# A change to a kernel

A Trainium2 kernel in Tile. Each change is traced through the code before it is run; then its result is given, and at the end why.

## The inputs

From the reference program:

~~~python
D_MODEL = 1024
BATCH = 1
SEQ = 512
DEPTH = 1
GRID_W = 64
HEAD_DIM = 64
N_Q_HEADS = 8
N_KV_HEADS = 2
GQA_GROUP = N_Q_HEADS // N_KV_HEADS
ATTN_W = N_Q_HEADS * HEAD_DIM
KV_W = N_KV_HEADS * HEAD_DIM
Q_BLOCK = 128
ROPE_THETA = 10000.0
SSD_HEAD_DIM = 64
SSD_HEADS = 8
SSD_W = SSD_HEADS * SSD_HEAD_DIM
SSD_GROUPS = 2
HEADS_PER_GROUP = SSD_HEADS // SSD_GROUPS
D_STATE = 64
D_CONV = 7
CONV_CH = SSD_W + 2 * SSD_GROUPS * D_STATE
CHUNK = 128
SPLIT_SIZES = (ATTN_W, KV_W, KV_W, SSD_W, CONV_CH, 2 * SSD_HEADS, 2 * D_MODEL)
IN_PROJ = sum(SPLIT_SIZES)
N_EXPERT_GROUPS = 4
EXPERTS_PER_GROUP = 4
N_EXPERTS = N_EXPERT_GROUPS * EXPERTS_PER_GROUP
TOP_K_IN_GROUP = 2
D_EXPERT = 512
EPS = 1e-6
kernel_name = "hybrid_gqa_ssd_hiermoe_block"
_drawn_inputs = setup_inputs
def setup_inputs(seed: int = 0) -> dict:
    key = jax.random.key(seed)
    ks = jax.random.split(key, 24)
    f32 = jnp.float32
    L = DEPTH
    def nrm(k, shape, fan_in):
        return jax.random.normal(k, shape, f32) * (fan_in ** -0.5)
    def gain(k, shape):
        return 1.0 + 0.02 * jax.random.normal(k, shape, f32)
    dt0 = jnp.exp(jax.random.uniform(ks[9], (L, 2, SSD_HEADS), f32, math.log(1e-3), math.log(1e-1)))
    dt_bias = dt0 + jnp.log(-jnp.expm1(-dt0))
    return {
        "x": jax.random.normal(ks[0], (BATCH, SEQ, D_MODEL), f32),
        "norm_mix_w": gain(ks[1], (L, D_MODEL)),
        "w_in": nrm(ks[2], (L, D_MODEL, IN_PROJ), D_MODEL),
        "b_gate": 0.02 * jax.random.normal(ks[3], (L, 2 * D_MODEL), f32),
        "q_norm_w": gain(ks[4], (L, HEAD_DIM)),
        "k_norm_w": gain(ks[5], (L, HEAD_DIM)),
        "w_attn_o": nrm(ks[6], (L, ATTN_W, D_MODEL), ATTN_W),
        "conv_w": nrm(ks[7], (L, D_CONV, CONV_CH), D_CONV),
        "conv_b": 0.02 * jax.random.normal(ks[8], (L, CONV_CH), f32),
        "dt_bias": dt_bias,
        "a_log": jnp.log(jax.random.uniform(ks[10], (L, 2, SSD_HEADS), f32, 1.0, 16.0)),
        "d_skip": 1.0 + 0.1 * jax.random.normal(ks[11], (L, SSD_HEADS), f32),
        "ssd_norm_w": gain(ks[12], (L, SSD_W)),
        "w_ssd_o": nrm(ks[13], (L, SSD_W, D_MODEL), SSD_W),
        "w_out": nrm(ks[14], (L, D_MODEL, D_MODEL), D_MODEL),
        "norm_ffn_w": gain(ks[15], (L, D_MODEL)),
        "w_router_group": nrm(ks[16], (L, D_MODEL, N_EXPERT_GROUPS), D_MODEL),
        "b_router_group": 0.01 * jax.random.normal(ks[17], (L, N_EXPERT_GROUPS), f32),
        "w_router_expert": nrm(ks[18], (L, D_MODEL, N_EXPERTS), D_MODEL),
        "b_router_expert": 0.01 * jax.random.normal(ks[19], (L, N_EXPERTS), f32),
        "w1": nrm(ks[20], (L, N_EXPERTS, D_MODEL, D_EXPERT), D_MODEL),
        "w3": nrm(ks[21], (L, N_EXPERTS, D_MODEL, D_EXPERT), D_MODEL),
        "w2": nrm(ks[22], (L, N_EXPERTS, D_EXPERT, D_MODEL), D_EXPERT),
    }
def setup_inputs(seed=0):
    import zlib
    import numpy as np
    out = dict(_drawn_inputs(seed))
    spreads = {}
    factors = {'b_gate': 4.849,
     'q_norm_w': 8.0,
     'k_norm_w': 8.0,
     'norm_ffn_w': 2.86,
     'b_router_group': 4.088,
     'b_router_expert': 8.0}
    for name, (base, spread) in spreads.items():
        noise = np.random.default_rng([zlib.crc32(name.encode()), seed]).standard_normal(out[name].shape)
        drawn = base * np.exp(spread * noise) if base else spread * noise
        out[name] = __import__('jax').numpy.asarray(drawn.astype(out[name].dtype))
    for name, factor in factors.items():
        out[name] = (out[name] * factor).astype(out[name].dtype)
    return out
~~~

## The kernel

This version passes the check below. Parts that the changes do not touch are left out, as marked.

~~~python
import math
from contextlib import ExitStack
import numpy as np
import concourse.bass as bass
import concourse.tile as tile
from concourse import mybir
from concourse._compat import with_exitstack
F32 = mybir.dt.float32
F32R = mybir.dt.float32r
BF16 = mybir.dt.bfloat16
I32 = mybir.dt.int32
AF = mybir.ActivationFunctionType
ALU = mybir.AluOpType
AX = mybir.AxisListType
PSUM = bass.MemoryType.PSUM
P = 128
S = 512
D = 1024
NT = S // P
KD = D // P
NH = 8
HD = 64
NE = 16
DE = 512
EPS = 1e-6
C_ID, C_TF, C_TB, C_TS, C_IO = 0, 128, 256, 384, 512
C_TOK = 640
C_TC = 644
C_COS = 652
C_SIN = C_COS + 256
C_N = C_SIN + 256
NB_RAW, NB_WHL = 3, 2
NA8, NA4, NA2 = 4, 8, 9
NE4, NE4B, NE4C = 16, 8, 1
NG, AHEAD = 3,2
HP = 100000
SK = (1, 2, 3, 4, 6, 7, 3)
SB = 4
ORD = "z0 z1 x4 x5 z2 x0 x1 z3 x2 x3"
P_A = (4, 4, 12, 3, 2, 2, 3, 2)
SPL = 2
F_C = 4
F_D = 4
F_E = 1.5
PSB = {"mm": 2, "sc": 3, "tp": 2, "ac": 1}
CAP, OVF = 96, 104
R_CW, R_CB, R_BG, R_SN, R_NF, R_N = 32, 74, 80, 96, 100, 108
def constants():
    c = np.zeros((P, C_N), np.float32)
    p = np.arange(P)
    c[:, C_ID:C_ID + P] = np.eye(P)
    c[:, C_TF:C_TF + P] = p[:, None] <= p[None, :]
    c[:, C_TB:C_TB + P] = p[:, None] >= p[None, :]
    c[:, C_TS:C_TS + P] = p[:, None] < p[None, :]
    c[:, C_IO:C_IO + P] = p[None, :]
    for t in range(NT):
        c[:, C_TOK + t] = t * P + p
        c[:, C_TC + 2 * t] = p
        c[:, C_TC + 2 * t + 1] = t * P
    tok = np.arange(S)
    half = HD // 2
    inv = (np.float32(10000.0) ** (-np.arange(0, half, 2, dtype=np.float32) / np.float32(half))).astype(np.float32)
    ang_r = (tok // 64).astype(np.float32)[:, None] * inv[None, :]
    ang_c = (tok % 64).astype(np.float32)[:, None] * inv[None, :]
    cos = np.concatenate([np.cos(ang_r)] * 2 + [np.cos(ang_c)] * 2, axis=1)
    sin = np.concatenate([-np.sin(ang_r), np.sin(ang_r), -np.sin(ang_c), np.sin(ang_c)], axis=1)
    c[:, C_COS:C_COS + 256] = cos.reshape(NT, P, HD).transpose(1, 0, 2).reshape(P, 256)
    c[:, C_SIN:C_SIN + 256] = sin.reshape(NT, P, HD).transpose(1, 0, 2).reshape(P, 256)
    return c
@with_exitstack
def tile_block(ctx: ExitStack, tc: tile.TileContext, x, norm_mix_w, w_in, b_gate, q_norm_w, k_norm_w,
               w_attn_o, conv_w, conv_b, dt_bias, a_log, d_skip, ssd_norm_w, w_ssd_o, w_out,
               norm_ffn_w, w_router_group, b_router_group, w_router_expert, b_router_expert,
               w1, w3, w2, consts, out):
    nc = tc.nc
    V, A, T, G = nc.vector, nc.scalar, nc.tensor, nc.gpsimd
    x, out = x[0], out[0]
    ctx.enter_context(tc.manual_schedule(engines={nc.sync.engine}))
    cp = ctx.enter_context(tc.tile_pool(name="cp", bufs=1))
    tiny = ctx.enter_context(tc.tile_pool(name="tiny", bufs=2))
    rawp = ctx.enter_context(tc.tile_pool(name="rawp", bufs=NB_RAW))
    whl = ctx.enter_context(tc.tile_pool(name="whl", bufs=NB_WHL))
    psp = ctx.enter_context(tc.tile_pool(name="psp", bufs=2, space=PSUM))
# ... lines 84 to 86 left out
    def bank(tag, nm):
        return psp.tile([P, 512], F32, tag=tag, name=nm, bufs=PSB[tag])
    def pool(name, side=None):
        st = ExitStack()
        p = st.enter_context(tc.tile_pool(name=name, bufs=1, side=side, reuse_waits="tile"))
        return p, st
    def alloc(pl_, tag, kb, bufs):
        def f(nm, dt=F32, pat=None, **kw):
            t_ = pl_.tile([P, kb * 256], dt, tag=tag, name=nm, bufs=bufs)
            return t_.rearrange(pat, **kw) if pat else t_
        return f
    def rsqrt(y, v, n, nm, tmp=None):
        if tmp is None:
            t = tiny.tile([P, n], I32, tag="rq_t%d" % n, name=nm + "_t")
            a = tiny.tile([P, n], F32, tag="rq_a%d" % n, name=nm + "_a")
        else:
            t, a = tmp
        V.tensor_scalar(t, v.bitcast(I32), 1, None, op0=ALU.logical_shift_right)
        V.tensor_scalar(y.bitcast(I32), t, -1, 0x5F3759DF, op0=ALU.mult, op1=ALU.add)
        for _ in range(3):
            V.tensor_tensor(a, y, y, op=ALU.mult)
            V.scalar_tensor_tensor(a, a, -0.5, v, op0=ALU.mult, op1=ALU.mult)
            V.scalar_tensor_tensor(y, a, 1.5, y, op0=ALU.add, op1=ALU.mult)
    def split(hi, lo, src):
        A.activation(hi, src, AF.Copy)
        V.tensor_tensor(lo, src, hi.bitcast(F32), op=ALU.subtract)
    wpools, wcount = [whl], [0]
    r4 = alloc(rawp, "raw", 4, NB_RAW)
    def hl_pair(nm):
        wp = wpools[wcount[0] % len(wpools)]
        wcount[0] += 1
        return [wp.tile([P, 1024], F32R, tag=x_, name=nm + "_" + x_) for x_ in ("hi", "lo")]
    def wsplit(raw, k, n, nm, after=None):
        hi, lo = [t_[:, :k * n].rearrange("p (k n) -> p k n", k=k) for t_ in hl_pair(nm)]
        if after:
            with tc.issue_after(after[0].ins):
                A.activation(hi, raw, AF.Copy)
            with tc.issue_after(after[1].ins):
                V.tensor_tensor(lo, raw, hi.bitcast(F32), op=ALU.subtract)
        else:
            with tc.high_priority(HP):
                split(hi, lo, raw)
        return hi, lo
    def piece(k, n, nm, parts):
        raw = rawp.tile([P, 1024], F32, tag="raw", name=nm + "_r")[:, :k * n].rearrange("p (k n) -> p k n", k=k)
        for (a, b, s) in parts:
            nc.sync.dma_start(raw[:, :, a:b], s)
        return wsplit(raw, k, n, nm)
    def mm3(ps, lh, ll, rh, rl, first, last):
        T.matmul(ps, lhsT=lh, rhs=rh, start=first, stop=False)
        T.matmul(ps, lhsT=lh, rhs=rl, start=False, stop=False)
        T.matmul(ps, lhsT=ll, rhs=rh, start=False, stop=last)
# ... lines 139 to 146 left out
    def a2(nm, dt=F32, pat=None, **kw):
        t_ = ap1.tile([P, 520], dt, tag="a2", name=nm, bufs=NA2)[:, 0:512]
        return t_.rearrange(pat, **kw) if pat else t_
# ... lines 150 to 156 left out
    def load_x(t):
        xt = xp2[t // 2][:, t % 2, :]
        nc.sync.dma_start(xt, x[t * P:(t + 1) * P, :])
        xts.append(xt)
    KV_K = (0, 3, 6, 8)
    load_x(0)
    load_x(1)
    for k0, k1 in zip(KV_K[:-1], KV_K[1:]):
        raw = r4("kv_r%d" % k0)[:, :(k1 - k0) * 272].rearrange("p (k n) -> p k n", n=272)
        nc.sync.dma_start(raw[:, :, 0:256], w_in_v[:, k0:k1, 512:768])
        nc.sync.dma_start(raw[:, :, 256:272], w_in_v[:, k0:k1, 2048:2064])
        kvraw.append(raw)
    nc.scalar.dma_start(nmw, norm_mix_w[0].partition_broadcast(P))
    cst = cp.tile([P, C_COS], F32, name="cst")
# ... lines 171 to 175 left out
    identr = cp.tile([P, P], F32R, name="identr")
    ones = cp.tile([P, P], F32, name="ones")
    G.memset(ones, 1.0)
    rows = cp.tile([P, P], F32, name="rows")
    G.memset(rows, 0.0)
    pc = cp.tile([P, R_N], F32, name="pc")
    prm = cp.tile([P, 180], F32, name="prm")
# ... lines 183 to 186 left out
    wr = cp.tile([P, KD, 20], F32, name="wr")
# ... lines 188 to 192 left out
    qkr = [qp.tile([P, 640], F32, tag="qk", name="qk%d" % t, bufs=4) for t in range(NT)]
    v_s = qp.tile([P, NT, 2, P], F32R, tag="v_s", name="v_s")
    dtr = cp.tile([P, NT, 16], F32, name="dtr")
    kvw, qw = [], []
    def tok_weights():
        for k0, k1, raw in zip(KV_K[:-1], KV_K[1:], kvraw):
            n = (k1 - k0) * 272
            pair = hl_pair("kv%d" % k0) if k1 < KD else [kvl[:, 0:n], kvl[:, n:2 * n]]
            pair = [t_[:, :n].rearrange("p (k n) -> p k n", n=272) for t_ in pair]
            split(pair[0], pair[1], raw)
            kvw.extend([(pair[0][:, k, :], pair[1][:, k, :]) for k in range(k1 - k0)])
        qw[:] = [[g8("qw%s%d" % (x_, i), F32R, "p (k n) -> p k n", k=4) for x_ in "hl"] for i in range(2)]
        for k0 in range(0, KD, 2):
            raw = r4("q_r%d" % k0, F32, "p (k n) -> p k n", k=2)
            nc.sync.dma_start(raw, w_in_v[:, k0:k0 + 2, 0:512])
            if k0 in (2, 6):
                load_x(2 if k0 == 2 else 3)
            kk = k0 % 4
            split(qw[k0 // 4][0][:, kk:kk + 2, :], qw[k0 // 4][1][:, kk:kk + 2, :], raw)
    def tok_proj(t):
        bk = bank("sc", "kv_b%d" % t)
        ts_ = slice(t * P, (t + 1) * P)
        for k in range(KD):
            mm3(bk[:, :272], hTh[k // 4][:, k % 4, ts_], hTl[k // 4][:, k % 4, ts_],
                kvw[k][0], kvw[k][1], k == 0, k == KD - 1)
        A.activation(qkr[t][:, 512:640], bk[:, 0:128], AF.Copy)
        vv = bk[:, 128:256].rearrange("p (g d) -> p g d", g=2)
        split(v_s[:, t, :, 0:64], v_s[:, t, :, 64:128], vv)
        V.tensor_tensor(dtr[:, t, :], bk[:, 256:272], prm[:, 0:16], op=ALU.add)
        bk = bank("mm", "q_b%d" % t)
        for k in range(KD):
            wh, wl = qw[k // 4]
            mm3(bk, hTh[k // 4][:, k % 4, ts_], hTl[k // 4][:, k % 4, ts_], wh[:, k % 4, :], wl[:, k % 4, :],
                k == 0, k == KD - 1)
        A.activation(qkr[t][:, 0:512], bk, AF.Copy)
    ss1 = cp.tile([P, NT], F32, name="ss1")
    rs1 = cp.tile([P, NT], F32, name="rs1")
    def norm1(t):
        tt = slice(t, t + 1)
        a_ = A.activation(xsq, xts[t], AF.Square, accum_out=ss1[:, tt])
        V.tensor_scalar(ss1[:, tt], ss1[:, tt], 1.0 / D, EPS, op0=ALU.mult, op1=ALU.add)
        rsqrt(rs1[:, tt], ss1[:, tt], 1, "rs1_%d" % t)
        v_ = V.scalar_tensor_tensor(xts[t], xts[t], rs1[:, tt], nmw, op0=ALU.mult, op1=ALU.mult)
        for kb in range(2):
            pt = bank("tp", "ptx%d_%d" % (t, kb))
            for j in range(4):
                T.transpose(pt[:, j * P:(j + 1) * P], xts[t][:, (kb * 4 + j) * P:(kb * 4 + j + 1) * P], ident)
            split(hTh[kb][:, :, t * P:(t + 1) * P], hTl[kb][:, :, t * P:(t + 1) * P],
                  pt.rearrange("p (k s) -> p k s", k=4))
        return a_, v_
    ssq = cp.tile([P, NT, 10], F32, name="ssq")
    rsq = cp.tile([P, NT, 10], F32, name="rsq")
    def qk_norm(t):
        t1 = b4("sq%d" % t)[:, 0:640]
        A.activation(t1, qkr[t], AF.Square)
        V.reduce_sum(ssq[:, t, :], t1.rearrange("p (h d) -> p h d", d=HD), axis=AX.X)
        V.tensor_scalar(ssq[:, t, :], ssq[:, t, :], 1.0 / HD, EPS, op0=ALU.mult, op1=ALU.add)
        rsqrt(rsq[:, t, :], ssq[:, t, :], 10, "rsqk%d" % t)
        t1 = b4("rt%d" % t)[:, 0:640]
        qv = qkr[t].rearrange("p (h d) -> p h d", d=HD)
        V.tensor_tensor(qv, qv, rsq[:, t, :].unsqueeze(2).to_broadcast([P, 10, HD]), op=ALU.mult)
        for j, (a, n) in enumerate(((0, 8), (8, 2))):
# ... lines 255 to 260 left out
            V.tensor_tensor(qv[:, a:a + n, :], qv[:, a:a + n, :],
                            wc[:, j, t, :].unsqueeze(1).to_broadcast([P, n, HD]), op=ALU.mult)
        V.tensor_tensor(qkr[t], qkr[t], t1, op=ALU.add)
    _, v_h = norm1(0)
    with tc.issue_after(v_h.ins):
        tok_weights()
        wsw = cp.tile([P, 2, HD], F32, name="wsw")
# ... lines 268 to 276 left out
        for j in range(2):
            w_ = prm[:, 32 + 64 * j:96 + 64 * j]
            sc = 1.0 / math.sqrt(HD) if j == 0 else 1.0
            for src, base, dst in ((w_, 0, wc), (wsw[:, j, :], 256, ws)):
                V.scalar_tensor_tensor(dst[:, j], cs_t[:, base:base + 256].rearrange("p (t d) -> p t d", t=NT), sc,
                                       src.unsqueeze(1).to_broadcast([P, NT, HD]), op0=ALU.mult, op1=ALU.mult)
    norm1(1)
# ... lines 284 to 293 left out
    dsk = cp.tile([4, 2], F32, name="dsk")
# ... lines 295 to 307 left out
    rc = cp.tile([P, NT, NE, 5], BF16, name="rc")
    V.tensor_copy(rc[:, :, :, 0:2],
                  cst[:, C_TC:C_TC + 8].rearrange("p (t j) -> p t j", j=2).unsqueeze(2).to_broadcast([P, NT, NE, 2]))
    tkd = cp.tile([P, NT], F32, name="tkd")
    V.tensor_scalar(tkd, cst[:, C_TOK:C_TOK + NT], float(1 - S), None, op0=ALU.add)
    onb = cp.tile([P, P], BF16, name="onb")
    tsb = cp.tile([P, P], BF16, name="tsb")
# ... lines 315 to 317 left out
    aexp = cp.tile([P, 16], F32, name="aexp")
# ... lines 319 to 323 left out
    BC = a4("BC", F32, "p (k s) -> p k s", k=2)
# ... lines 325 to 329 left out
    def xc(m):
        return xT[:, m, :] if m < 4 else BC[:, m - 4, :]
    later, clock = [], [0.0, 0]
    def defer(n, f):
        later.append((clock[1] + n, f))
    def ev_x(m, bk):
        u_ = ap1.tile([P, 520], F32, tag="a2", name="up%d" % m, bufs=NA2)
        def head():
            V.memset(u_[:, 0:3], 0.0)
            V.memset(u_[:, S + 3:S + 6], 0.0)
            A.activation(u_[:, 3:S + 3], bk, AF.Copy)
            A.activation(xc(m), u_[:, 0:S], AF.Identity,
                         scale=pc[:, R_CW + m:R_CW + m + 1], bias=pc[:, R_CB + m:R_CB + m + 1])
        def taps(q0, q1):
            for q in range(q0, q1):
                i = R_CW + q * 6 + m
                V.scalar_tensor_tensor(xc(m), u_[:, q:q + S], pc[:, i:i + 1], xc(m), op0=ALU.mult, op1=ALU.add)
        defer(1, head)
        defer(3, lambda: taps(1, 4))
        defer(6, lambda: taps(4, 7))
        defer(10, lambda: A.activation(xc(m), xc(m), AF.Silu))
        def tok():
            pt = bank("tp", "pxt%d" % m)
            for c in range(NT):
                T.transpose(pt[:, c * P:(c + 1) * P], xc(m)[:, c * P:(c + 1) * P], ident)
            dst = B_tok if m == 4 else x_tok[:, :, m * P:(m + 1) * P]
            defer(1, lambda: A.activation(dst, pt.rearrange("p (c n) -> p c n", c=NT), AF.Copy))
        def cd():
            for g in range(2):
                for hf in range(2):
                    A.activation(Cd[hf * 64:(hf + 1) * 64, g, :], BC[g * 64:(g + 1) * 64, 1, :], AF.Copy)
        defer(14, cd if m == 5 else tok)
    def ev_z(m, bk):
        defer(1, lambda: A.activation(zs[:, m, :], bk, AF.Silu))
    def ev_g(m, bk):
        if m % 4 == 0:
            gat.append(g8("gat%d" % (m // 4), F32, K4, k=4))
        g_ = gat[m // 4]
        defer(1, lambda: A.activation(g_[:, m % 4, :], bk, AF.Identity, bias=pc[:, R_BG + m:R_BG + m + 1]))
    chunks = [(c_[0], int(c_[1:])) for c_ in ORD.split()]
    chunks += [("g", m) for m in range(16) if ("g", m) not in chunks]
    base = {"x": (1280, ev_x), "z": (768, ev_z), "g": (2064, ev_g)}
    craw, csplit = {}, {}
    def chunk_load(i):
        if i < len(chunks):
            kind, m = chunks[i]
            c0 = base[kind][0] + m * P
            craw[i] = r4("wc_r%d" % i, F32, "p (k n) -> p k n", k=KD)
            nc.sync.dma_start(craw[i], w_in_v[:, :, c0:c0 + P])
    def chunk_split(i):
        if i < len(chunks):
            hi, lo = [t_.rearrange("p (k n) -> p k n", k=KD) for t_ in hl_pair("wc%d" % i)]
            raw = craw.pop(i)
            csplit[i] = hi, lo
            A.activation(hi, raw, AF.Copy)
            defer(1, lambda: V.tensor_tensor(lo, raw, hi.bitcast(F32), op=ALU.subtract))
            defer(1, lambda: chunk_load(i + NB_RAW))
    def stream():
        for i, (kind, m) in enumerate(chunks):
            wh, wl = csplit.pop(i)
            bk = bank("mm", "%s_b%d" % (kind, m))
            for k in range(KD):
                mm3(bk, wh[:, k, :], wl[:, k, :], hTh[k // 4][:, k % 4, :], hTl[k // 4][:, k % 4, :],
                    k == 0, k == KD - 1)
                if k == SPL:
                    chunk_split(i + 1)
                if k == KD - 1:
                    base[kind][1](m, bk)
                yield
    units = stream()
    def tick():
        clock[1] += 1
        for r_ in sorted([r_ for r_ in later if r_[0] <= clock[1]], key=lambda r_: r_[0]):
            later.remove(r_)
            r_[1]()
    def fill(n):
        clock[0] += n
        while clock[0] >= 1:
            clock[0] -= 1
            next(units, None)
            tick()
    for i in range(NB_RAW):
        chunk_load(i)
    chunk_split(0)
    tick()
    fill(P_A[0])
    def pair_split(dst, src):
        A.activation(dst[:, :, 0, :], src, AF.Copy)
        V.tensor_tensor(dst[:, :, 1, :], src, dst[:, :, 0, :].bitcast(F32), op=ALU.subtract)
    def head_t(tiles, j, nm):
        pt = psp.tile([P, 512], F32R, tag="sc", name=nm, bufs=PSB["sc"])
        for t in range(NT):
            T.transpose(pt[:, t * P:(t + 1) * P], tiles[t][:, j, :, :].rearrange("p a d -> p (a d)"), identr)
        return pt.bitcast(F32)
    def t64(nm, f=NT * 16):
        return cp.tile([P, f], F32, name=nm)
    dt, da, An, wend, etot = [t64(n).rearrange("p (c d h) -> p c d h", c=NT, d=2)
                              for n in ("dt", "da", "An", "wend", "etot")]
    def fl(ap):
        return ap.rearrange("p c d h -> p (c d h)")
    dr2 = dtr.rearrange("p c d -> p (c d)")
    sf = a2("sf")
    u, r, s_, z_, pl = [sf[:, i * 64:(i + 1) * 64] for i in range(5)]
    V.scalar_tensor_tensor(u, dr2, -1.0, dr2, op0=ALU.mult, op1=ALU.min)
    A.activation(u, u, AF.Exp)
    fill(P_A[1])
    V.tensor_scalar(r, u, 2.0, None, op0=ALU.add)
    V.reciprocal(r, r)
    V.tensor_tensor(s_, u, r, op=ALU.mult)
    V.tensor_tensor(z_, s_, s_, op=ALU.mult)
    V.tensor_scalar(pl, z_, 1.0 / 17, None, op0=ALU.mult)
    for n in (15, 13, 11, 9, 7, 5, 3):
        V.scalar_tensor_tensor(pl, pl, 1.0 / n, z_, op0=ALU.add, op1=ALU.mult)
    V.scalar_tensor_tensor(pl, pl, 1.0, s_, op0=ALU.add, op1=ALU.mult)
    V.tensor_scalar(u, dr2, 0.0, None, op0=ALU.max)
    V.scalar_tensor_tensor(fl(dt), pl, 2.0, u, op0=ALU.mult, op1=ALU.add)
    V.scalar_tensor_tensor(da.rearrange("p c d h -> p c (d h)"), dt.rearrange("p c d h -> p c (d h)"), -1.0,
                           aexp.unsqueeze(1).to_broadcast([P, NT, 16]), op0=ALU.mult, op1=ALU.mult)
    fill(P_A[2])
    pa = bank("sc", "pa")
    T.matmul(pa[:, 0:32], lhsT=trif, rhs=da[:, :, 0, :], start=True, stop=True)
    T.matmul(pa[:, 32:64], lhsT=trib, rhs=da[:, :, 1, :], start=True, stop=True)
    T.matmul(pa[:, 64:128], lhsT=ones, rhs=fl(da), start=True, stop=True)
    fill(P_A[3])
    for d in range(2):
        V.tensor_copy(An[:, :, d, :], pa[:, d * 32:(d + 1) * 32].rearrange("p (c h) -> p c h", h=8))
    V.tensor_tensor(fl(wend), pa[:, 64:128], fl(An), op=ALU.subtract)
    A.activation(fl(etot), pa[:, 64:128], AF.Exp)
    A.activation(wend, wend, AF.Exp)
    fill(P_A[4])
    V.tensor_tensor(wend, wend, dt, op=ALU.mult)
    pat = bank("sc", "pat")
    T.transpose(pat[:64, :P], fl(An), ident)
    fill(P_A[5])
    at_s = cp.tile([64, P], F32, name="at_s")
    V.tensor_copy(at_s, pat[:64, :P])
# ... lines 466 to 469 left out
    for t in range(NT):
        k_ = b2("kd%d" % t, F32R, "p (g j a d) -> p g j a d", g=2, j=2, a=2)
        src = qkr[t][:, 512:640].rearrange("p (g d) -> p g d", g=2)
        for a_ in range(2):
            A.activation(k_[:, :, 0, a_, :], src, AF.Copy)
        for a_ in range(2):
            V.tensor_tensor(k_[:, :, 1, a_, :], src, k_[:, :, 0, 0, :].bitcast(F32), op=ALU.subtract)
        kd.append(k_.rearrange("p g j a d -> p (g j) a d"))
        fill(P_A[6])
    for g in range(2):
        for j_, dst in enumerate((ksh, ksl)):
            ph = head_t(kd, 2 * g + j_, "pk%d_%d" % (g, j_))
            fill(P_A[7])
            A.activation(dst[:, g, :], ph, AF.Copy)
    fill(8 * max(i for i, c_ in enumerate(chunks) if c_[0] == "x") + 24 - clock[1])
    St = a8("St", F32, K4, k=4)
    Sa = a8("Sa", F32, K4, k=4)
    xws = {}
    def state_in(c):
        xw = a4("xw%d" % c, F32, "p (d h q) -> p d h q", d=2, h=8)
        for d in range(2):
            V.tensor_tensor(xw[:, d], x_tok[:, c, :].rearrange("p (h q) -> p h q", q=64),
                            wend[:, c, d, :].unsqueeze(2).to_broadcast([P, 8, 64]), op=ALU.mult)
        xws[c] = xw
    def state(c):
        xw = xws.pop(c)
        for g in range(2):
            st = bank("sc", "st%d_%d" % (c, g))
            for d in range(2):
                T.matmul(st[d * 64:(d + 1) * 64, :256], lhsT=B_tok[:, c, g * 64:(g + 1) * 64],
                         rhs=xw[:, d, g * 4:g * 4 + 4, :].rearrange("p h q -> p (h q)"), start=True, stop=True)
            A.activation(St[:, c, g * 256:(g + 1) * 256], st[:, :256], AF.Copy)
    def carry(i):
        d, cur = i
        nxt = cur + 1 - 2 * d
        sl = slice(d * 64, d * 64 + 64)
        if cur == (0, 3)[d]:
            V.memset(Sa[sl, cur, :], 0.0)
            V.tensor_copy(Sa[sl, nxt, :], St[sl, cur, :])
        else:
            V.tensor_tensor(Sa[sl, nxt, :].rearrange("p (h q) -> p h q", q=64),
                            Sa[sl, cur, :].rearrange("p (h q) -> p h q", q=64),
                            etot[sl, cur, d, :].unsqueeze(2).to_broadcast([64, 8, 64]), op=ALU.mult)
            V.tensor_tensor(Sa[sl, nxt, :], Sa[sl, nxt, :], St[sl, cur, :], op=ALU.add)
    yT = g8("yT", F32, K4, k=4)
    ssd, pys = {}, {}
    def parts(u):
        c, g = divmod(u, 2)
        return c, g, "%d_%d" % (c, g), slice(c * P, (c + 1) * P)
# ... lines 519 to 531 left out
    def ssd_decay(u):
        c, g, un, cs = parts(u)
        gs_ = slice(g * 64, (g + 1) * 64)
        Ab, E2 = ssd[u]
        pcb = bank("sc", "pcb" + un)
        T.matmul(pcb[:, :P], lhsT=BC[gs_, 0, cs], rhs=BC[gs_, 1, cs], start=True, stop=True)
        seg = a4("seg" + un, F32, "p (d h i) -> p d h i", d=2, h=4)
# ... lines 539 to 542 left out
        A.activation(seg, seg, AF.Exp, scale=-1.0)
        A.activation(E2, E2, AF.Exp)
        ssd[u] = pcb, seg, E2
    def ssd_mix(u):
        c, g, un, cs = parts(u)
        pcb, seg, E2 = ssd[u]
        cbm = tiny.tile([P, 2, P], F32, tag="cbm", name="cbm" + un)
# ... lines 550 to 556 left out
        M = a2("M" + un, F32, "p (h i) -> p h i", h=4)
        V.tensor_tensor(M, seg[:, 0], seg[:, 1], op=ALU.add)
        V.tensor_tensor(E2, E2, Cd[:, g, cs].unsqueeze(1).to_broadcast([P, 4, P]), op=ALU.mult)
        ssd[u] = M, E2
    def ssd_out(u):
# ... lines 562 to 564 left out
        py = pys[c]
        M, E2 = ssd.pop(u)
        for hh in range(4):
            h = g * 4 + hh
# ... lines 569 to 571 left out
        if g == 1:
            defer(1, lambda: y_out(c))
    ps_ = bank("sc", "pssq")
    def y_out(c):
        cs = slice(c * P, (c + 1) * P)
        for m in range(4):
            V.scalar_tensor_tensor(yT[:, m, cs], xT[:, m, cs], pc[:, m:m + 1], pys[c][:, m * P:(m + 1) * P],
                                   op0=ALU.mult, op1=ALU.add)
        V.tensor_tensor(yT[:, :, cs], yT[:, :, cs], zs[:, :, cs], op=ALU.mult)
        defer(2, lambda: A.activation(zs[:, :, cs], yT[:, :, cs], AF.Square))
        defer(4, lambda: y_ss(c))
    def y_ss(t):
        for m in range(4):
            T.matmul(ps_[:, 2 * t:2 * t + 2], lhsT=zs[:, m, t * P:(t + 1) * P], rhs=ones[:, 0:2],
                     start=(m == 0), stop=(m == 3))
    def run(steps, n):
        for i in sorted(steps):
            for _, f, a in sorted(steps[i], key=lambda r_: r_[0]):
                f(a)
            fill(n(i))
    steps = {}
    def at(i, o, f, a):
        steps.setdefault(i, []).append((o, f, a))
# ... lines 595 to 599 left out
    for u in range(2 * NT):
# ... lines 601 to 603 left out
        at(SB + u + 2, 2, ssd_out, u)
    run(steps, lambda i: F_C if i < SB else F_D)
    vy = cp.tile([P, NT], F32, name="vy")
    ry = cp.tile([P, NT], F32, name="ry")
    attT_h = a8("attT_h", F32R, K4, k=4)
    attT_l = a8("attT_l", F32R, K4, k=4)
    ssdT_h = a8("ssdT_h", F32R, K4, k=4)
    ssdT_l = a8("ssdT_l", F32R, K4, k=4)
    def y_norm():
        V.tensor_scalar(vy, ps_[:, 0:2 * NT].rearrange("p (t j) -> p t j", j=2)[:, :, 0], 1.0 / 512, EPS,
                        op0=ALU.mult, op1=ALU.add)
        rsqrt(ry, vy, NT, "rsy")
        defer(2, y_rr)
    def y_rr():
        rr = bank("sc", "prr")
        for t in range(NT):
            T.matmul(rr[:, t * P:(t + 1) * P], lhsT=ry[:, t:t + 1].to_broadcast([P, P]), rhs=ident,
                     start=True, stop=True)
        for m in range(4):
            defer(1 + 2 * m, lambda m=m: y_scale(m, rr))
    def y_scale(m, rr):
        V.tensor_tensor(yT[:, m, :], yT[:, m, :], rr, op=ALU.mult)
        sw = pc[:, R_SN + m:R_SN + m + 1]
        A.activation(ssdT_h[:, m, :], yT[:, m, :], AF.Copy, scale=sw)
        V.scalar_tensor_tensor(ssdT_l[:, m, :], yT[:, m, :], sw, ssdT_h[:, m, :].bitcast(F32),
                               op0=ALU.mult, op1=ALU.subtract)
    defer(7, y_norm)
    ar, qss, qd = None, {}, None
    def q_heads(h):
        nonlocal qd
        if h % 4 == 0:
            qd = []
            for i in range(2):
                q2_ = b4("qd%d_%d" % (h, i), F32R, "p (t h a d) -> p t h a d", t=2, h=4, a=2)
                for t in range(2):
                    pair_split(q2_[:, t], qkr[2 * i + t][:, h * HD:(h + 4) * HD].rearrange("p (h d) -> p h d", d=HD))
                    qd.append(q2_[:, t])
        qss[h] = b2("qs%d" % h, F32R)
        A.activation(qss[h], head_t(qd, h % 4, "pqt%d" % h), AF.Copy)
    prs, pts, pos, ars = {}, {}, {}, {}
    scs, sms = {}, {}
    def scores(u):
        h, qt = divmod(u, NT)
        kv = h // 4
        sc = scs[u] = bank("sc", "sc%d" % u)
        ql = qss[h][:, qt * P:(qt + 1) * P]
        T.matmul(sc, lhsT=ql, rhs=ksh[:, kv, :], start=True, stop=False)
        T.matmul(sc, lhsT=ql, rhs=ksl[:, kv, :], start=False, stop=True)
    def softmax(u):
        sc = scs.pop(u)
        nm = tiny.tile([P, 1], F32, tag="nm", name="nm%d" % u, bufs=4)
        V.tensor_reduce(nm, sc, axis=AX.X, op=ALU.max, negate=True)
        pr_ = prs[u] = b2("pr%d" % u)
        sm = sms[u] = tiny.tile([P, 1], F32, tag="sm", name="sm%d" % u, bufs=4)
        A.activation(pr_, sc, AF.Exp, bias=nm, accum_out=sm)
    def normalize(u):
        sm, pr_ = sms.pop(u), prs[u]
        V.reciprocal(sm, sm)
        V.tensor_scalar(pr_, pr_, sm, None, op0=ALU.mult)
    def probs_t(u):
        pr_ = prs.pop(u)
        pt = scs[u] = bank("tp", "ppt%d" % u)
        for kt in range(NT):
            T.transpose(pt[:, kt * P:(kt + 1) * P], pr_[:, kt * P:(kt + 1) * P], ident)
    def probs_split(u):
        if u % 2 == 0:
            pts[u // 2] = [b4("PT%s%d" % (x_, u // 2), F32R, "p (k q) -> p k q", k=NT) for x_ in "hl"]
        PTh, PTl = pts[u // 2]
        q2 = slice((u % 2) * P, (u % 2 + 1) * P)
        split(PTh[:, :, q2], PTl[:, :, q2], scs.pop(u).rearrange("p (k q) -> p k q", k=NT))
    def values(j):
        h, qh = divmod(j, 2)
        if qh == 0:
            pos[h] = bank("ac", "po%d" % h)
        PTh, PTl = pts.pop(j)
        o = pos[h][:, qh * 256:(qh + 1) * 256]
        for kt in range(NT):
            T.matmul(o, lhsT=v_s[:, kt, h // 4, :], rhs=PTh[:, kt, :], start=(kt == 0), stop=False)
            T.matmul(o, lhsT=v_s[:, kt, h // 4, :], rhs=PTl[:, kt, :], start=False, stop=(kt == NT - 1))
    def head_out(h):
        hb = (h % 2) * 64
        if h % 2 == 0:
            ars[0] = b2("ar%d" % h)
        ar = ars[0]
        tm = b2("tm%d" % h)[0:64, :]
        po = pos.pop(h)
        A.activation(tm, po[64:128, :], AF.Copy)
        V.tensor_tensor(ar[hb:hb + 64, :], po[0:64, :], tm, op=ALU.add)
        if h % 2 == 1:
            split(attT_h[:, h // 2, :], attT_l[:, h // 2, :], ar)
    steps = {}
    for u in range(NH * NT):
        at(u, 3, scores, u)
        at(u + SK[0], 6, softmax, u)
        at(u + SK[1], 4, normalize, u)
        at(u + SK[2], 2, probs_t, u)
        at(u + SK[3], 5, probs_split, u)
    for h in range(NH):
        at(h * NT - SK[6], 7, q_heads, h)
        for qh in range(2):
            at(h * NT + 2 * qh + 1 + SK[4], 1, values, 2 * h + qh)
        at(h * NT + 3 + SK[5], 0, head_out, h)
    run(steps, lambda i: F_E)
    fill(1000)
    for i in range(4):
        A.activation(gat[i], gat[i], AF.Sigmoid)
    order.close()
    hp_x.close()
    mp, mp_x = pool("mp", "right")
    m8 = alloc(mp, "m8", 8, 4)
    mTh = [m8("mTh%d" % i, F32R, K4, k=4) for i in range(2)]
    mTl = [m8("mTl%d" % i, F32R, K4, k=4) for i in range(2)]
    wa_v = w_attn_o[0].rearrange("(k p) f -> p k f", p=P)
    wo_v = w_ssd_o[0].rearrange("(k p) f -> p k f", p=P)
    for b in range(4):
        for j in range(2):
            m = 2 * b + j
            raw = r4("wm_r%d" % m, F32, "p (k n) -> p k n", k=KD)
            nc.sync.dma_start(raw[:, 0:4, :], wa_v[:, :, m * P:(m + 1) * P])
            nc.sync.dma_start(raw[:, 4:8, :], wo_v[:, :, m * P:(m + 1) * P])
            wh, wl = wsplit(raw, KD, P, "wm%d" % m)
            pA = bank("mm", "pA%d" % m)
            for k in range(4):
                mm3(pA, wh[:, k, :], wl[:, k, :], attT_h[:, k, :], attT_l[:, k, :], k == 0, k == 3)
            pS = bank("mm", "pS%d" % m)
            for k in range(4):
                mm3(pS, wh[:, 4 + k, :], wl[:, 4 + k, :], ssdT_h[:, k, :], ssdT_l[:, k, :], k == 0, k == 3)
            ga, gs = gat[m // 4][:, m % 4, :], gat[2 + m // 4][:, m % 4, :]
            V.tensor_tensor(ga, ga, pA, op=ALU.mult)
            V.tensor_tensor(gs, gs, pS, op=ALU.mult)
            V.tensor_tensor(ga, ga, gs, op=ALU.add)
            split(mTh[m // 4][:, m % 4, :], mTl[m // 4][:, m % 4, :], ga)
    ap1_x.close()
    qp_x.close()
    gp_x.close()
    ep = ctx.enter_context(tc.tile_pool(name="ep", bufs=1, reuse_waits="tile"))
    e4 = alloc(ep, "e4", 4, NE4)
    whl2 = ctx.enter_context(tc.tile_pool(name="whl2", bufs=2, reuse_waits="tile"))
# ... lines 742 to 745 left out
    wr_h = cp.tile([P, KD, 20], F32R, name="wr_h")
    wr_l = cp.tile([P, KD, 20], F32R, name="wr_l")
    V.tensor_tensor(wr, wr, pc[:, R_NF:R_NF + KD].unsqueeze(2).to_broadcast([P, KD, 20]), op=ALU.mult)
    split(wr_h, wr_l, wr)
    mk = cp.tile([P, NT, NE], BF16, name="mk")
    cw = cp.tile([P, NT, NE], F32, name="cw")
    x2h = [lp.tile([P, 2, D], F32, tag="x2", name="x2_%d" % i, bufs=2) for i in range(2)]
# ... lines 753 to 758 left out
    def wout_piece(nh, kq):
        return piece(2, 512, "wt%d_%d" % (nh, kq), [(0, 512, wv[:, kq * 2:kq * 2 + 2, nh * 512:(nh + 1) * 512])])
    def wout_mm(bk, t, kq, w):
        for k in range(2):
            kk = kq * 2 + k
            ts_ = slice(t * P, (t + 1) * P)
            mm3(bk, mTh[kk // 4][:, kk % 4, ts_], mTl[kk // 4][:, kk % 4, ts_], w[0][:, k, :], w[1][:, k, :],
                kk == 0, kk == KD - 1)
    def x2_add(t, nh, bk):
        ns = slice(nh * 512, (nh + 1) * 512)
        xs = x2h[t // 2][:, t % 2, ns]
        V.tensor_tensor(xs, xs, bk, op=ALU.add)
        sqj = lp.tile([P, 512], F32, tag="sqj", name="sqj%d_%d" % (t, nh))
        A.activation(sqj, xs, AF.Square, accum_out=ssh[:, t, nh:nh + 1])
    lgb = {}
    def u_half(t, kb):
        uh = l2("uh%d_%d" % (t, kb), F32R, K4, k=4)
        ul = l2("ul%d_%d" % (t, kb), F32R, K4, k=4)
        pt = bank("tp", "ph2_%d_%d" % (t, kb))
        for j in range(4):
            T.transpose(pt[:, j * P:(j + 1) * P], x2h[t // 2][:, t % 2, (kb * 4 + j) * P:(kb * 4 + j + 1) * P], ident)
        split(uh, ul, pt.rearrange(K4, k=4))
        if kb == 0:
            lgb[t] = bank("sc", "plg%d" % t)
        pl_ = lgb[t]
        for k in range(4):
            kk = kb * 4 + k
            mm3(pl_[:20, :P], wr_h[:, kk, :], wr_l[:, kk, :], uh[:, k, :], ul[:, k, :], kk == 0, kk == KD - 1)
    def logits_t(t):
        lgT = lp.tile([20, P], F32, tag="lgT", name="lgT%d" % t)
        V.tensor_copy(lgT, lgb[t][:20, :P])
        T.transpose(plt_[:, t * 20:(t + 1) * 20], lgT, ident[:20, :20])
    plt_ = bank("ac", "plt")
    ssh = cp.tile([P, NT, 2], F32, name="ssh")
    ss2 = cp.tile([P, NT], F32, name="ss2")
    rs2 = cp.tile([P, NT], F32, name="rs2")
    def h2_out(t0, t1):
        tp_ = slice(t0, t1)
        V.reduce_sum(ss2[:, tp_], ssh[:, tp_, :], axis=AX.X)
        V.tensor_scalar(ss2[:, tp_], ss2[:, tp_], 1.0 / D, EPS, op0=ALU.mult, op1=ALU.add)
        rsqrt(rs2[:, tp_], ss2[:, tp_], t1 - t0, "rs2_%d" % t0)
        for t in range(t0, t1):
            V.scalar_tensor_tensor(us[t], x2h[t // 2][:, t % 2, :], rs2[:, t:t + 1], nfw, op0=ALU.mult, op1=ALU.mult)
            G.dma_start(h2_d[t * P:(t + 1) * P, :], us[t])
    def rt(nm, shape, dt_=F32):
        return lp.tile([P] + shape, dt_, tag="r_" + nm, name="r_" + nm)
    lg = rt("lg", [NT, 20])
    def lg_t(t):
        V.scalar_tensor_tensor(lg[:, t, :], plt_[:, t * 20:(t + 1) * 20], rs2[:, t:t + 1], prm[:, 160:180],
                               op0=ALU.mult, op1=ALU.add)
    tags = ("mm", "mm", "sc", "sc")
    pos = [bank(tags[t], "px0_%d" % t) for t in range(NT)]
    for kq in range(4):
        w = wout_piece(0, kq)
        for t in range(NT):
            wout_mm(pos[t], t, kq, w)
    for t in range(NT):
        x2_add(t, 0, pos[t])
    wl4 = [wout_piece(1, kq) for kq in range(4)]
    for t in range(NT):
        u_half(t, 0)
        bk = bank("mm", "px1_%d" % t)
        for kq in range(4):
            wout_mm(bk, t, kq, wl4[kq])
# ... lines 823 to 836 left out
    def b4_(a):
        return a.unsqueeze(2).to_broadcast([P, n5, 4])
# ... lines 839 to 844 left out
    V.reduce_max(mx5, lv, axis=AX.X)
    V.tensor_tensor(pr, lv, b4_(mx5), op=ALU.subtract)
    a_exp = A.activation(pr, pr, AF.Exp)
    V.reduce_sum(sm5, pr, axis=AX.X)
    V.reciprocal(sm5, sm5)
    V.tensor_tensor(pr, pr, b4_(sm5), op=ALU.mult)
# ... lines 851 to 854 left out
    V.reduce_sum(wn, beat, axis=AX.X)
# ... lines 856 to 859 left out
    for t in range(NT):
        V.scalar_tensor_tensor(mk[:, t, :].rearrange("p (g k) -> p g k", g=4),
                               wnv[:, t, 4:20].rearrange("p (g k) -> p g k", g=4), 1.5,
                               go[:, t, :].unsqueeze(2).to_broadcast([P, 4, 4]), op0=ALU.is_gt, op1=ALU.mult)
    pp = bank("sc", "pp")
    for t in range(NT):
        o = pp[:, t * NE:(t + 1) * NE]
# ... lines 867 to 869 left out
    slot = cp.tile([P, NT, NE], F32, name="slot")
    V.scalar_tensor_tensor(slot, mk, -1.0, tkd.unsqueeze(2).to_broadcast([P, NT, NE]), op0=ALU.add, op1=ALU.mult)
    V.tensor_tensor(slot, slot, pp[:, 0:NT * NE].rearrange("p (t e) -> p t e", t=NT), op=ALU.add)
    oh0 = lp.tile([P, NT, CAP], F32, tag="oh0", name="oh0")
    v_oh = V.tensor_tensor(oh0, iota[:, :CAP].unsqueeze(1).to_broadcast([P, NT, CAP]),
# ... lines 875 to 877 left out
    for kb in range(2):
        pt = bank("tp", "pg0_%d" % kb)
        for j in range(4):
            for t in range(NT):
                T.matmul(pt[:, j * P:j * P + CAP], lhsT=us[t][:, (kb * 4 + j) * P:(kb * 4 + j + 1) * P],
                         rhs=oh0[:, t, :], start=(t == 0), stop=(t == NT - 1))
        split(hh0[:, kb * 4:kb * 4 + 4, :], hl0[:, kb * 4:kb * 4 + 4, :], pt.rearrange(K4, k=4)[:, :, :CAP])
    df = rt("df", [NT, NE])
    wsum = rt("wsum", [NT])
# ... lines 887 to 889 left out
    V.reduce_sum(wsum, cw, axis=AX.X)
    V.reciprocal(wsum, wsum)
    V.tensor_tensor(cw, cw, wsum.unsqueeze(2).to_broadcast([P, NT, NE]), op=ALU.mult)
    V.tensor_tensor(cw, cw, gv.unsqueeze(2).to_broadcast([P, NT, NE]), op=ALU.mult)
    V.tensor_copy(rc[:, :, :, 2], cw)
    V.tensor_tensor(df, cw, rc[:, :, :, 2], op=ALU.subtract)
    V.tensor_copy(rc[:, :, :, 3], df)
    V.tensor_tensor(df, df, rc[:, :, :, 3], op=ALU.subtract)
    V.tensor_copy(rc[:, :, :, 4], df)
    pcn = bank("sc", "pcn")
    for t in range(NT):
        T.matmul(pcn[:, 0:NE], lhsT=onb, rhs=mk[:, t, :], start=(t == 0), stop=(t == NT - 1))
    cnt = cp.tile([P, NE], F32, name="cnt")
# ... lines 903 to 908 left out
    def hilo(tag, bufs, k, nm, n):
        t_ = xp.tile([P, k, OVF], F32R, tag=tag, name=nm, bufs=bufs)
        return t_[:, :, :n]
    def slots(sl, rhs_cols, nm, n):
        pi = bank("tp", "pi" + nm)
        oh = xp.tile([P, NT, OVF], BF16, tag="oh", name="oh" + nm, bufs=2)
# ... lines 915 to 919 left out
        ix = tiny.tile([P, 1], I32, tag="ix", name="ix" + nm, bufs=6)
        V.tensor_scalar(ix[:n], pi[:n, 0:1], pi[:n, 1:2], None, op0=ALU.add)
        ti = tiny.tile([P, 1], F32, tag="ti", name="ti" + nm, bufs=6)
        V.reduce_sum(ti[:n], pi[:n, 2:5], axis=AX.X)
        return ix, ti[:n]
    def stage0(sl, rhs_cols, nm, n=CAP):
        with tc.high_priority(2 * HP):
            ix, c = slots(sl, rhs_cols, nm, n)
        if nm == "e0":
            return ix, c, None
        g = gb("g" + nm)
        G.indirect_dma_start(g[:n], None, h2_d, bass.IndirectOffsetOnAxis(ap=ix[:n, 0:1], axis=0))
        return ix, c, g
    e4c = alloc(xp, "e4c", 4, NE4C)
    cyc = [e4] * NE4 + [e4b] * NE4B + [e4c] * NE4C + [r4] * NB_RAW
    raws = cyc[:-2] + cyc * NE
    ecount = [0]
    def epiece(src, k, n, nm, after=None):
        raw = raws[ecount[0]](nm + "_r", F32, "p (k n) -> p k n", k=k)
        ecount[0] += 1
        nc.sync.dma_start(raw, src)
        return wsplit(raw, k, n, nm, after)
    def tokens_in(st, nm, n=CAP):
        ix, c, g = st
        hh_ = hilo("hh", 4, KD, "hh" + nm, n)
        hl_ = hilo("hh", 4, KD, "hl" + nm, n)
        with tc.high_priority(2 * HP):
            for kb in range(2):
                pt = bank("tp", "pg%s_%d" % (nm, kb))
                for j in range(4):
                    T.transpose(pt[:, j * P:j * P + n], g[:n, (kb * 4 + j) * P:(kb * 4 + j + 1) * P], ident[:n, :n])
                split(hh_[:, kb * 4:kb * 4 + 4, :], hl_[:, kb * 4:kb * 4 + 4, :],
                      pt.rearrange("p (k s) -> p k s", k=4)[:, :, :n])
        return ix, c, hh_, hl_
    def up(st, w, nm, n=CAP, after=None):
        ix, c, hh_, hl_ = st
        p_ = bank("mm", "p" + nm)
        for q in range(4):
            wh, wl = epiece(w[:, q * 2:q * 2 + 2, :], 2, 512, "%s_%d" % (nm, q), after)
            for k in range(2):
                kk = q * 2 + k
                mm3(p_[:n], hh_[:, kk, :], hl_[:, kk, :], wh[:, k, :], wl[:, k, :], kk == 0, kk == KD - 1)
        return p_
    def gate(st, pu, pv, nm, n=CAP):
        sl = b2("sl" + nm)
        with tc.high_priority(2 * HP):
            A.activation(sl[:n], pu[:n], AF.Silu)
            V.tensor_tensor(sl[:n], sl[:n], pv[:n], op=ALU.mult)
        return st[0], st[1], sl
    def gated(st, nm, n=CAP):
        ix, c, sl = st
        gh = hilo("gh", 4, 4, "gh" + nm, n)
        gl = hilo("gh", 4, 4, "gl" + nm, n)
        with tc.high_priority(2 * HP):
            pt = bank("tp", "pq" + nm)
            for j in range(4):
                T.transpose(pt[:, j * P:j * P + n], sl[:n, j * P:(j + 1) * P], ident[:n, :n])
            split(gh, gl, pt.rearrange("p (k s) -> p k s", k=4)[:, :, :n])
        return ix, c, gh, gl
    def down(st, w2s, nm, n=CAP):
        ix, c, gh, gl = st
        py = [bank("sc", "y%d%s" % (nb, nm)) for nb in range(2)]
        for k in range(4):
            wh, wl = epiece(w2s[:, k:k + 1, :], 1, D, "w%s_%d" % (nm, k))
# ... lines 984 to 987 left out
        for nb in range(2):
            A.activation(y[:n, nb * 512:(nb + 1) * 512], py[nb][:n], AF.Copy, scale=c)
        G.indirect_dma_start(out, bass.IndirectOffsetOnAxis(ap=ix[:n, 0:1], axis=0), y[:n], None,
                             compute_op=ALU.add)
    w1v = w1[0].rearrange("e (k p) f -> e p k f", p=P)
    w3v = w3[0].rearrange("e (k p) f -> e p k f", p=P)
    w2v = w2[0].rearrange("e (k p) f -> e p k f", p=P)
    def do0(e):
        return stage0(slot[:, :, e], lambda t: rc[:, t, e, :], "e%d" % e)
    s0 = {e: do0(e) for e in range(AHEAD)}
    hx = s0[0][:2] + (hh0, hl0)
# ... lines 999 to 1013 left out
    nxi = cp.tile([P, NE + 1], I32, name="nxi")
    nxf = cp.tile([P, NE + 1], F32, name="nxf")
    V.tensor_scalar(nxf[:, 0:NE], cnt, CAP + 0.5, None, op0=ALU.is_gt)
    for th in [CAP + OVF * i + 0.5 for i in (1, 2, 3)]:
        V.scalar_tensor_tensor(nxf[:, 0:NE], cnt, th, nxf[:, 0:NE], op0=ALU.is_gt, op1=ALU.add)
    V.reduce_sum(nxf[:, NE:NE + 1], nxf[:, 0:NE], axis=AX.X)
    V.tensor_copy(nxi, nxf)
    tab = cp.tile([P, NE, 2 * NT], F32, name="tab")
# ... lines 1022 to 1024 left out
    cur = cp.tile([P, 2 * NT], F32, name="cur")
    rcx = cp.tile([P, NT, 5], BF16, name="rcx")
    dfx = cp.tile([P, NT], F32, name="dfx")
    tot = nc.values_load(nxi[0:1, NE:NE + 1], min_val=0, max_val=64)
    with tc.If(tot > 0):
        with tc.For_i(0, NE) as e:
            nx_e = nc.values_load(nxi[0:1, bass.ds(e, 1)], min_val=0, max_val=4)
            with tc.If(nx_e > 0):
                nc.sync.dma_start(cur, tab_d[bass.ds(e, 1)].rearrange("o p j -> p (o j)"))
                V.tensor_copy(rcx[:, :, 0:2], rc[:, :, 0, 0:2])
                V.tensor_copy(rcx[:, :, 2], cur[:, NT:])
                V.tensor_tensor(dfx, cur[:, NT:], rcx[:, :, 2], op=ALU.subtract)
                V.tensor_copy(rcx[:, :, 3], dfx)
                V.tensor_tensor(dfx, dfx, rcx[:, :, 3], op=ALU.subtract)
# ... lines 1039 to 1050 left out
_INS = ["x", "norm_mix_w", "w_in", "b_gate", "q_norm_w", "k_norm_w", "w_attn_o", "conv_w", "conv_b",
        "dt_bias", "a_log", "d_skip", "ssd_norm_w", "w_ssd_o", "w_out", "norm_ffn_w",
        "w_router_group", "b_router_group", "w_router_expert", "b_router_expert", "w1", "w3", "w2"]
def kernel(**inputs):
# ... lines 1055 to 1060 left out
    for name, a in vals.items():
        arrays["in_%s_dram" % name] = a
        args.append(nc.dram_tensor("in_%s_dram" % name, a.shape, mybir.dt.from_np(a.dtype), kind="ExternalInput").ap())
    args.append(nc.dram_tensor("out_0_dram", (1, S, D), F32, kind="ExternalOutput").ap())
# ... lines 1065 to 1069 left out
~~~

## The check

Each version is built for the chip and then run in the instruction-level simulator with its race detector on. The run must end, and the outputs must be finite and agree with the reference within bounds. A version can fail by a data race, a semaphore race, a deadlock, NaN or inf, wrong values, a read of memory that it has not written, or a refusal by the build. The simulator fills memory that was never written with NaN and refuses most reads of bytes that still belong to an earlier tile. Tile gives a tile its slot at its first write; tiles of one tag take their slots in the order in which the code first writes them, while other ready work may be reordered; a deadlock over slots is found when the kernel is built. The race detector takes semaphore waits and drains, with what follows from them, as order. Queue order serves between TensorE's matmuls and transposes, except in the row-tile case below; on another engine it does not order a compute instruction's write after an earlier compute instruction's read, whatever the distance. It also counts as data races, when nothing orders them, two engines on one PSUM bank and 32-partition quadrant, reads included; two matmuls from different row tiles of one tiling mode into one bank and quadrant; and two Pool instructions in which different Q7 cores both read or both write the same 16 partitions, the cores being counted from each operand's start partition. A wait on an engine's compute instruction covers its earlier compute instructions. Most reads of SBUF or PSUM bytes last written under another tensor's name are refused, padding included.

## Change 1, to the kernel above

~~~diff
--- before.py
+++ after.py
@@ -34,7 +34,8 @@
 NE4, NE4B, NE4C = 16, 8, 1
 NG, AHEAD = 3,2
 HP = 100000
-SK = (1, 2, 3, 4, 6, 7, 3)
+SK = (1, 2, 4, 5, 7, 8, 3)
+LOD = 2
 SB = 4
 ORD = "z0 z1 x4 x5 z2 x0 x1 z3 x2 x3"
 P_A = (4, 4, 12, 3, 2, 2, 3, 2)
@@ -382,8 +383,8 @@
             raw = craw.pop(i)
             csplit[i] = hi, lo
             A.activation(hi, raw, AF.Copy)
-            defer(1, lambda: V.tensor_tensor(lo, raw, hi.bitcast(F32), op=ALU.subtract))
-            defer(1, lambda: chunk_load(i + NB_RAW))
+            defer(LOD, lambda: V.tensor_tensor(lo, raw, hi.bitcast(F32), op=ALU.subtract))
+            defer(LOD, lambda: chunk_load(i + NB_RAW))
     def stream():
         for i, (kind, m) in enumerate(chunks):
             wh, wl = csplit.pop(i)
@@ -417,7 +418,7 @@
         A.activation(dst[:, :, 0, :], src, AF.Copy)
         V.tensor_tensor(dst[:, :, 1, :], src, dst[:, :, 0, :].bitcast(F32), op=ALU.subtract)
     def head_t(tiles, j, nm):
-        pt = psp.tile([P, 512], F32R, tag="sc", name=nm, bufs=PSB["sc"])
+        pt = psp.tile([P, 512], F32R, tag="mm", name=nm, bufs=PSB["mm"])
         for t in range(NT):
             T.transpose(pt[:, t * P:(t + 1) * P], tiles[t][:, j, :, :].rearrange("p a d -> p (a d)"), identr)
         return pt.bitcast(F32)
@@ -684,13 +685,18 @@
         hb = (h % 2) * 64
         if h % 2 == 0:
             ars[0] = b2("ar%d" % h)
-        ar = ars[0]
+        ar, po = ars[0], pos.pop(h)
         tm = b2("tm%d" % h)[0:64, :]
-        po = pos.pop(h)
         A.activation(tm, po[64:128, :], AF.Copy)
-        V.tensor_tensor(ar[hb:hb + 64, :], po[0:64, :], tm, op=ALU.add)
-        if h % 2 == 1:
-            split(attT_h[:, h // 2, :], attT_l[:, h // 2, :], ar)
+        def out_add():
+            V.tensor_tensor(ar[hb:hb + 64, :], po[0:64, :], tm, op=ALU.add)
+            if h % 2 == 1:
+                defer(2, out_split)
+        def out_split():
+            A.activation(attT_h[:, h // 2, :], ar, AF.Copy)
+            defer(2, lambda: V.tensor_tensor(attT_l[:, h // 2, :], ar, attT_h[:, h // 2, :].bitcast(F32),
+                                             op=ALU.subtract))
+        defer(1, out_add)
     steps = {}
     for u in range(NH * NT):
         at(u, 3, scores, u)
~~~

### Trace

1. The diff, hunk by hunk.
- Hunk 1: `SK` goes from (1, 2, 3, 4, 6, 7, 3) to (1, 2, 4, 5, 7, 8, 3). `probs_t`, `probs_split`, `values` and `head_out` each move one step later. This touches `b2` tiles `pr`, `b4` tiles `PT`, and PSUM tags "tp" (2 bufs) and "ac" (1 buf). The new constant is `LOD = 2`.
- Hunk 2: in `chunk_split`, the write of `lo` (tag "lo" of `whl`) and `chunk_load(i + NB_RAW)` (tag "raw", 3 bufs) are deferred by 2 ticks instead of 1.
- Hunk 3: the `head_t` PSUM tile moves from tag "sc" (3 bufs) to tag "mm" (2 bufs). It is used for `pk` and `pqt`.
- Hunk 4: in `head_out`, the add into `ar` is deferred 1 tick, the `attT_h` copy 2 more and the `attT_l` subtract 2 more. This touches `po` ("ac"), `tm`, `ar`, `attT_h` and `attT_l`.

2. Hunk 2: how the clock runs. `defer(n, f)` stores `clock[1] + n`. `tick()` does `clock[1] += 1` and runs every entry with `r_[0] <= clock[1]`. `fill` does `next(units, None)` first and `tick()` second. One unit of `stream()` emits one `mm3` for one `k`, then yields.

3. Hunk 2: a middle chunk, for example i = 1 split while chunk 0 streams. At `k == SPL` (k = 2) `chunk_split(i + 1)` runs at clock c. The `lo` write is due at c + 2, the tick that follows the k = 3 unit. The first reader is chunk i+1 at k = 0, six units after the split. The writer is traced four units ahead of it. The last chunk behaves the same, and `if i < len(chunks)` ends the chain. The middle and last trips are closed.

4. Hunk 2: the first chunk. The prologue reads:
`for i in range(NB_RAW): chunk_load(i)`, `chunk_split(0)`, `tick()`, `fill(P_A[0])`.
- Clock 0: `chunk_split(0)` emits `A.activation(hi, raw, AF.Copy)` and sets `csplit[0] = hi, lo`. The `lo` subtract is due at 0 + LOD = 2. It was due at 1 before the change.
- `tick()` sets the clock to 1. Before the change 1 <= 1 held and `lo` was written here. Now 2 <= 1 is false and nothing runs.
- `fill(4)`, first trip: `next(units)` pops `csplit[0]`, takes `bank("mm", "z_b0")` and calls `mm3(bk, wh[:, 0, :], wl[:, 0, :], ...)`.
- The third line of `mm3` is `T.matmul(ps, lhsT=ll, rhs=rh, start=False, stop=last)` with `ll = wl[:, 0, :]`. That is columns 0:128 of tile `wc0_lo` on 128 partitions.
- Only after that does `tick()` reach clock 2 and emit `V.tensor_tensor(lo, raw, hi.bitcast(F32), op=ALU.subtract)`.

5. Does anything write `wc0_lo` earlier? `hl_pair("wc0")` makes a fresh tile, `wp.tile([P, 1024], F32R, tag=x_, name=nm + "_" + x_)`, and the deferred subtract is its only writer. No printed line between `chunk_split(0)` and `fill(P_A[0])` adds a second tick, and that stretch has no omitted lines. In trace order the k = 0 matmul is therefore a read with no earlier write, and the subtract follows it as a write after a read. Tag "lo" has `NB_WHL = 2` slots. `tok_weights` has already used both through `hl_pair("kv0")` and `hl_pair("kv3")`; k1 = 8 uses `kvl` instead. Whichever slot `wc0_lo` gets holds bytes last written as `kv0_lo` or `kv3_lo`, in columns 0:816 (3 × 272), which cover 0:128. The matmul thus reads bytes of an earlier tile, and the check refuses that. The fault follows from trace order and holds on every schedule. The units k = 1 to 7 come after clock 2 and read written data. Since a slot is given at the first write and this read precedes it, the build could object first; the Trainium skill does not say.

6. Hunk 2: the raw ring. `chunk_load(i + 3)` is deferred with the same n and appended after the `lo` write. `sorted` is stable, so the last reader of `raw` for chunk i is traced before the load that takes its slot. For chunk 1 the load is `chunk_load(4)`, and `craw.pop(4)` comes some 24 units later. No missing key and no slot cycle arise here.

7. Hunk 3: `head_t` on "mm" with 2 slots. The shape [128, 512] of 4-byte elements is one 2 KiB bank, and the totals stay 2 + 3 + 2 + 1 = 8 banks.
- Clock at the key transposes: 1 + 4 + 4 + 12 + 3 + 2 + 2 = 28, plus 4 × 3 = 40 ticks. That is 39 units, provided the omitted lines 466 to 469 hold no `fill`.
- Chunk 4 (x0) has then done k = 0 to 6, and its bank is open. `pk0_0` needs the other slot, held by chunk 3 (x5), whose reader `head` ran one tick after unit 32.
- `fill(2)` ends chunk 4 and starts chunk 5 at k = 0, which needs chunk 4's slot. Its reader `head`, deferred by 1 at clock 40, is traced at tick 41, before that unit.
- `A.activation(dst[:, g, :], ph, AF.Copy)` then frees `pk0_0`, and `pk0_1` takes that slot while chunk 5 stays open. `pk1_0` and `pk1_1` follow during k = 2 to 6 of chunk 5.
Every slot has its last reader traced before the next first write. For `pqt`, the copy into `qss[h]` follows the transposes in the same statement, so the slot is released at once.

8. Hunk 1: step order for unit u. `scores` runs at u, `softmax` at u+1, `normalize` at u+2, `probs_t` at u+4 and `probs_split` at u+5. `scs[u]` is popped at u+1 and reused at u+4, so the keys do not clash. `values(2h+qh)` runs at 4h + 2qh + 8. Its last input, u = 4h + 2qh + 1, is split at 4h + 2qh + 6, earlier. On "tp", within a step `probs_t` (order 2) for u+1 precedes `probs_split` (order 5) for u, so two tiles are live in two slots. Each `pr` lives one step longer. The buffer counts of `b2` and `b4` are in omitted lines, so that pressure cannot be counted.

9. Hunk 4: the single "ac" bank. `values(2h+1)` runs at step 4h+10, `head_out(h)` at 4h+11 and `values(2h+2)` at 4h+12. `out_add` is due one tick after `head_out`. `fill(1.5)` gives at least one tick per step, so the last reader of `po` is traced before `po` of head h+1 is first written. `ar` and `po` are bound as locals, so a later `ars[0]` assignment does not redirect the closures. For h = 7 the chain of 1 + 2 + 2 ticks ends inside `fill(1000)`, before `mm3(pA, ...)` reads `attT_l`. `attT_h` is written before the subtract reads it. The operands and engines are those of `split`.

10. Weighing. Hunks 1, 3 and 4 close on the printed lines, apart from a possible slot deadlock on `b2` whose counts are not printed. Step 5 holds a fault that is certain on every schedule. It is met early in the run, at the first streamed chunk: the k = 0 matmul of chunk z0 reads `wc0_lo[:, 0:128]` before the subtract writes it. The forecast is a refused read of memory not written under that tile's name. A build refusal or a build-time deadlock is the lesser alternative.

Verdict before the run: it reads memory that it has not written, or goes out of bounds (chance of passing: 3 in 100).

### Result

The version read memory that it had not written, or went out of bounds.

~~~text
RuntimeError: Attempt to read data for sbuf tensor wc0_lo_663 (id: 90) accessed memory that's potentially conflicting with
  - kv0_lo_168 (line 119, id: 37)
~~~

## Trying a fix

Steps 4 and 5 found it: wc0_lo_663 (id 90) is read in the slot of kv0_lo_168 (line 119, id 37). Chunk 0 has one tick before its first matmul, so its subtract must be due at 1. Shortening that delay alone leaves clock and later chunks unchanged.

~~~diff
--- before.py
+++ after.py
@@ -384,6 +384,7 @@
             csplit[i] = hi, lo
             A.activation(hi, raw, AF.Copy)
-            defer(LOD, lambda: V.tensor_tensor(lo, raw, hi.bitcast(F32), op=ALU.subtract))
-            defer(LOD, lambda: chunk_load(i + NB_RAW))
+            n = LOD if i else 1
+            defer(n, lambda: V.tensor_tensor(lo, raw, hi.bitcast(F32), op=ALU.subtract))
+            defer(n, lambda: chunk_load(i + NB_RAW))
     def stream():
         for i, (kind, m) in enumerate(chunks):
~~~

For chunk 0 the subtract and chunk_load(3) run in the prologue's tick(), before the k = 0 matmul; every later chunk keeps LOD = 2 and is written four units ahead. No tile, tick or unit is added. The failing version got through the build to a refused read, so a slot deadlock in hunks 1, 3 or 4 is unlikely. What remains is a race or wrong value later in the attention steps, and the trace found none. Chance of passing: 90 in 100.

The patched version passed the check.

The run confirms that tracing chunk 0's subtract in the prologue's `tick()` removes the refused read; the patched version was not run on a chip. It is a cure, since the write now precedes its reader. It gives up the later issue for chunk 0 alone, and moves `chunk_load(3)` back as well, which the fault did not require. Hunks 1, 3 and 4 passed along with it and were not tested alone.

## Why change 1 failed

The deciding rule comes from the code: a deferred write must be traced before its first reader, since dependencies follow trace order. The refusal of stale bytes comes from the check. In the passing kernel `defer(1, ...)` matched the one `tick()`, which protected the same lines.

A chip would be harmed too: the failing version traces the matmul before the write, so nothing makes it wait for the write and stale low-order weights can enter the `zs` projection (not run).

The trace in hindsight. Steps 4 and 5 decided it, and both hold. One detail of step 7 is false: `ORD` makes chunk 4 z2, not x0 (x0 is chunk 5), so the reader that frees its bank is the deferred Silu copy of `ev_z`, not `head`; it is also deferred by 1 and traced at tick 41, so the slot argument stands. The result settles step 5's doubt: the build did not object to the early read, and the stale bytes were those of `kv0_lo`, not `kv3_lo`. Since the failing version was built, the doubt of steps 8 and 10 about a slot deadlock was already answered, and the patched version then ran to the end. Step 7's 39 units rested on left-out lines holding no `fill`, and step 8 left the pressure on `b2` and `b4` uncounted for want of their buffer counts; both said so.

To carry over. When the delay of a deferred write in a hand-clocked emission schedule is raised, count the ticks between the deferral and the first reader at every call site. Check above all the prologue call, whose tick count was fitted to the old delay.
